# A change to a kernel

A Trainium2 kernel in Tile. Each change is traced through the code before it is run; then its result is given, and at the end why.

## The inputs

From the reference program:

~~~python
D_MODEL = 1024
BATCH = 1
SEQ = 1024
DEPTH = 1
CONV_WIDTH = D_MODEL
CONV_K = 3
HEAD_DIM = 64
N_Q_HEADS = 8
N_KV_HEADS = 2
GQA_GROUP = N_Q_HEADS // N_KV_HEADS
WINDOW = 128
BLOCK = WINDOW
ROPE_THETA = 10000.0
Q_WIDTH = N_Q_HEADS * HEAD_DIM
KV_WIDTH = N_KV_HEADS * HEAD_DIM
D_FF = 2816
FFN_CONV_K = 3
EPS = 1e-5
IN_SIZES = (CONV_WIDTH, CONV_WIDTH, CONV_WIDTH, Q_WIDTH, KV_WIDTH, KV_WIDTH, D_MODEL, D_MODEL)
IN_WIDTH = sum(IN_SIZES)
IN_SPLITS = tuple(int(c) for c in np.cumsum(IN_SIZES)[:-1])
kernel_name = "hybrid_shortconv_swa_sinks_convffn"
_drawn_inputs = setup_inputs
def setup_inputs(seed: int = 0) -> dict:
    key = jax.random.key(seed)
    ks = jax.random.split(key, 20)
    f32 = jnp.float32
    def nrm(k, shape, scale):
        return jax.random.normal(k, shape, f32) * scale
    x = jax.random.normal(ks[0], (BATCH, SEQ, D_MODEL), f32)
    positions = jnp.broadcast_to(jnp.arange(SEQ, dtype=jnp.int32), (BATCH, SEQ))
    return {
        "x": x,
        "positions": positions,
        "norm_mix_w": 1.0 + nrm(ks[1], (DEPTH, D_MODEL), 0.02),
        "w_in": nrm(ks[2], (DEPTH, D_MODEL, IN_WIDTH), D_MODEL ** -0.5),
        "b_in": nrm(ks[3], (DEPTH, IN_WIDTH), 0.02),
        "conv_mix_w": nrm(ks[4], (DEPTH, CONV_K, CONV_WIDTH), CONV_K ** -0.5),
        "w_conv_out": nrm(ks[5], (DEPTH, CONV_WIDTH, D_MODEL), CONV_WIDTH ** -0.5),
        "w_attn_out": nrm(ks[6], (DEPTH, Q_WIDTH, D_MODEL), Q_WIDTH ** -0.5),
        "b_attn_out": nrm(ks[7], (DEPTH, D_MODEL), 0.02),
        "sinks": nrm(ks[8], (DEPTH, N_Q_HEADS), 1.0),
        "w_mix_out": nrm(ks[9], (DEPTH, D_MODEL, D_MODEL), D_MODEL ** -0.5),
        "norm_ffn_w": 1.0 + nrm(ks[10], (DEPTH, D_MODEL), 0.02),
        "w_ffn_up": nrm(ks[11], (DEPTH, D_MODEL, 2 * D_FF), D_MODEL ** -0.5),
        "ffn_conv_w": nrm(ks[12], (DEPTH, FFN_CONV_K, D_FF), FFN_CONV_K ** -0.5),
        "ffn_conv_b": nrm(ks[13], (DEPTH, D_FF), 0.02),
        "w_ffn_down": nrm(ks[14], (DEPTH, D_FF, D_MODEL), D_FF ** -0.5),
        "norm_final_w": 1.0 + nrm(ks[15], (D_MODEL,), 0.02),
    }
def setup_inputs(seed=0):
    import zlib
    import numpy as np
    out = dict(_drawn_inputs(seed))
    spreads = {}
    factors = {'norm_mix_w': 2.783,
     'b_attn_out': 44.096,
     'sinks': 64.0,
     'norm_ffn_w': 12.652,
     'ffn_conv_b': 17.574,
     'norm_final_w': 8.172,
     'b_in': 3.464}
    for name, (base, spread) in spreads.items():
        noise = np.random.default_rng([zlib.crc32(name.encode()), seed]).standard_normal(out[name].shape)
        drawn = base * np.exp(spread * noise) if base else spread * noise
        out[name] = __import__('jax').numpy.asarray(drawn.astype(out[name].dtype))
    for name, factor in factors.items():
        out[name] = (out[name] * factor).astype(out[name].dtype)
    return out
~~~

## The kernel

This version passes the check below.

~~~python
from contextlib import ExitStack
import numpy as np
import concourse.bass as bass
import concourse.tile as tile
from concourse import mybir
from concourse._compat import with_exitstack
F32 = mybir.dt.float32
F32R = mybir.dt.float32r
I32 = mybir.dt.int32
AF = mybir.ActivationFunctionType
ALU = mybir.AluOpType
P = 128
D = 1024
T = 1024
KC = D // P
NT = T // P
DFF = 2816
NF = DFF // P
NG = NF // 2
HD = 64
WIN = 128
EPS = 1e-5
N_ACT = 16
N_TMP = 2
N_WARM = (16, 2, 5)
SCALE = HD ** -0.5
MAGIC = 12582912.0
TWO_PI = 6.283185307179586
NEG = -3.0e38
COL_BIN = 0
COL_CW = COL_BIN + 46
COL_BAO = COL_CW + 24
COL_FW = COL_BAO + 8
COL_FB = COL_FW + 3 * NF
COL_SINK = COL_FB + NF
N_COL = COL_SINK + 8
CST_ID = 0
CST_FREQ = 128
CST_MASK = CST_FREQ + 32
N_CST = CST_MASK + 512
U_Q, U_K, U_V = 0, 4, 5
U_C, U_X, U_B = 6, 14, 22
U_GC, U_GA = 30, 38
def pieces_of_inv_two_pi(n):
    from fractions import Fraction
    rest = 1 / (2 * Fraction(314159265358979323846264338327950288419716939937510, 10 ** 50))
    out = []
    for _ in range(n):
        e = 0
        while rest * Fraction(2) ** e < 2 ** 11:
            e += 1
        k = int(rest * Fraction(2) ** e)
        out.append(float(Fraction(k) / Fraction(2) ** e))
        rest -= Fraction(k) / Fraction(2) ** e
    return out
@with_exitstack
def hybrid_kernel(ctx, tc, x, pos, cst, pcol, norms, w_in, w_ao, w_co, w_mix, w_up, w_down, out):
    nc = tc.nc
    const = ctx.enter_context(tc.tile_pool(name="const", bufs=1))
    big = ctx.enter_context(tc.tile_pool(name="big", bufs=1))
    midp = ctx.enter_context(tc.tile_pool(name="midp", bufs=2))
    actp = ctx.enter_context(tc.tile_pool(name="actp", bufs=N_ACT))
    tmpp = ctx.enter_context(tc.tile_pool(name="tmpp", bufs=N_TMP))
    rawp = ctx.enter_context(tc.tile_pool(name="rawp", bufs=2))
    wp = ctx.enter_context(tc.tile_pool(name="wp", bufs=3))
    small = ctx.enter_context(tc.tile_pool(name="small", bufs=3))
    psum = ctx.enter_context(tc.tile_pool(name="psum", bufs=4, space=bass.MemoryType.PSUM))
    def act(name, dt=F32, shape=(P, T)):
        return actp.tile(list(shape), dt, name=name, tag="act")
    def tmp(name, dt=F32, shape=(P, T)):
        return tmpp.tile(list(shape), dt, name=name, tag="tmp")
    def mid(name, dt=F32, shape=(P, 4, T)):
        return midp.tile(list(shape), dt, name=name, tag="mid")
    def ps(name, shape=(P, T)):
        return psum.tile(list(shape), F32, name=name, tag="mm")
    cst_sb = const.tile([P, N_CST], F32, name="cst_sb")
    pcol_sb = const.tile([P, N_COL], F32, name="pcol_sb")
    ident = cst_sb[:, CST_ID:CST_ID + P]
    masks = [cst_sb[:, CST_MASK + 256 * i:CST_MASK + 256 * (i + 1)] for i in range(2)]
    eps = const.tile([P, 1], F32, name="eps")
    def pc(i):
        return pcol_sb[:, i:i + 1]
    def norm_weights(i):
        wb = act(f"nw{i}")
        tc.keep_in_program_order(nc.scalar.dma_start(wb, norms[i:i + 1, :].broadcast_to([P, D])))
        return wb
    def load_unit(src, name):
        raw = rawp.tile([P, 1024], F32, name=f"raw_{name}", tag="raw")
        nc.sync.dma_start(raw, src)
        return raw
    def split_unit(raw, name, spare=False, eng=None):
        if spare:
            hi, lo = act(f"wh_{name}", F32R), act(f"wl_{name}", F32R)
        else:
            hl = wp.tile([P, 2, 1024], F32R, name=f"w_{name}", tag="w")
            hi, lo = hl[:, 0], hl[:, 1]
        split(raw, hi, lo, eng)
        return hi, lo
    def unit(src, name, spare=False):
        return split_unit(load_unit(src, name), name, spare)
    def split(src, hi, lo, eng=None):
        first = nc.scalar.copy(hi, src)
        (eng or nc.vector).tensor_sub(lo, src, hi.bitcast(F32))
        return first
    def mm3(dst, ah, al, bh, bl, first, last):
        nc.tensor.matmul(dst, ah, bh, start=first, stop=False)
        nc.tensor.matmul(dst, ah, bl, start=False, stop=False)
        nc.tensor.matmul(dst, al, bh, start=False, stop=last)
    def rstd_of(sums, name):
        st = small.tile([P, 6], F32, name=f"st_{name}", tag="st")
        if len(sums) > 1:
            nc.vector.tensor_add(st[:, 0:1], sums[0], sums[1])
            sums = [st[:, 0:1]]
        nc.scalar.activation(st[:, 2:3], sums[0], AF.Sqrt, bias=eps, scale=1.0 / D)
        nc.vector.tensor_scalar(st[:, 1:2], sums[0], 1.0 / D, EPS, op0=ALU.mult, op1=ALU.add)
        nc.vector.reciprocal(st[:, 3:4], st[:, 2:3])
        nc.vector.scalar_tensor_tensor(st[:, 4:5], st[:, 3:4], st[:, 1:2], st[:, 3:4], op0=ALU.mult, op1=ALU.mult)
        nc.vector.tensor_scalar(st[:, 4:5], st[:, 4:5], -0.5, 1.5, op0=ALU.mult, op1=ALU.add)
        nc.vector.tensor_mul(st[:, 5:6], st[:, 3:4], st[:, 4:5])
        return st[:, 5:6]
    def square_sum(xt, junk, name):
        ss = small.tile([P, 1], F32, name=f"ss_{name}", tag="ss", bufs=4)
        nc.scalar.activation(junk, xt, AF.Square, accum_out=ss)
        return ss
    def norm_rows(xt, wb, name):
        y = act(f"y_{name}")
        r = rstd_of([square_sum(xt, y, name)], name)
        nc.vector.scalar_tensor_tensor(y, xt, r, wb, op0=ALU.mult, op1=ALU.mult)
        return y
    turned = {}
    def norm_cols(y, u, t, name, step=None):
        if step is not True:
            tp = turned[name] = ps(f"tp_{name}", (P, KC, P))
            for kc in range(KC):
                nc.tensor.transpose(tp[:, kc], y[:, kc * P:(kc + 1) * P], ident)
        if step is not False:
            cols = slice(t * P, (t + 1) * P)
            split(turned[name], u[:, 0, :, cols], u[:, 1, :, cols])
    def gemm_part(acc, w, u, cols, kcs=range(KC)):
        for kc in kcs:
            f = slice(kc * P, (kc + 1) * P)
            mm3(acc[:, cols], w[0][:, f], w[1][:, f], u[:, 0, kc, cols], u[:, 1, kc, cols], kc == 0, kc == KC - 1)
    halves = [slice(h * 512, (h + 1) * 512) for h in range(2)]
    def gemm_feat(w, u, name):
        acc = ps(f"ps_{name}")
        for cols in halves:
            gemm_part(acc, w, u, cols)
        return acc
    def rope_angles():
        v = nc.vector
        c = pieces_of_inv_two_pi(5)
        rt = mid("rt")
        cost, sint = [rt[:, i].rearrange("p (t a b f) -> p t a b f", t=NT, a=2, b=2) for i in range(2)]
        ang, rr, f, acc, a1, ri = [rt[:, 2 + i // 4, (i % 4) * 256:(i % 4 + 1) * 256].rearrange("p (t f) -> p t f", t=NT) for i in range(6)]
        a1r, ri, a2 = a1.bitcast(F32R), ri.bitcast(I32), ang
        yield v.tensor_copy(posf, posi)
        yield v.tensor_mul(ang, posf.unsqueeze(2).broadcast_to([P, NT, 32]),
                           cst_sb[:, CST_FREQ:CST_FREQ + 32].unsqueeze(1).broadcast_to([P, NT, 32]))
        yield v.tensor_copy(a1r, ang)
        yield v.tensor_sub(ang, ang, a1)
        yield v.tensor_scalar_mul(f, a1, c[0])
        yield v.tensor_copy(ri, f)
        yield v.tensor_copy(rr, ri)
        yield v.tensor_sub(acc, f, rr)
        v = nc.gpsimd
        for a, ci in ((a2, c[0]), (a1, c[1]), (a2, c[1]), (a1, c[2])):
            yield v.tensor_scalar_mul(f, a, ci)
            yield v.tensor_scalar_add(rr, f, MAGIC)
            yield v.tensor_scalar_sub(rr, rr, MAGIC)
            yield v.tensor_sub(f, f, rr)
            yield v.tensor_add(acc, acc, f)
        v = nc.vector
        for a, ci in ((a2, c[2]), (a1, c[3]), (a2, c[3]), (a1, c[4])):
            yield v.scalar_tensor_tensor(acc, a, ci, acc, op0=ALU.mult, op1=ALU.add)
        yield v.tensor_scalar_add(f, acc, MAGIC)
        yield v.tensor_scalar_sub(f, f, MAGIC)
        yield v.tensor_sub(ang, acc, f)
        yield v.tensor_scalar_add(acc, acc, 0.25)
        yield v.tensor_scalar_add(f, acc, MAGIC)
        yield v.tensor_scalar_sub(f, f, MAGIC)
        yield v.tensor_sub(rr, acc, f)
        for i in range(2):
            for dst, src, sign in ((cost, rr, 1), (sint, ang, 2 * i - 1)):
                nc.scalar.activation(dst[:, :, :, i], src.unsqueeze(2).broadcast_to([P, NT, 2, 32]), AF.Sin, scale=sign * TWO_PI)
        tables.extend([cost, sint])
    def turn_on(n=99):
        for _ in zip(range(n), angles):
            pass
    def rope_table(src, name):
        tp = ps(f"tp_{name}", (P, NT, P))
        for t in range(NT):
            nc.tensor.transpose(tp[:, t], src[:, t].rearrange("p a b f -> p (a b f)"), ident)
        dst = act(name)
        nc.scalar.copy(dst, tp.rearrange("p t q -> p (t q)"))
        return dst
    posi = const.tile([P, NT], I32, name="posi")
    warm = const.tile([P, 1], F32, name="warm")
    posf = const.tile([P, NT], F32, name="posf")
    u = big.tile([P, 2, KC, T], F32R, name="u1", tag="u")
    tables = []
    angles = rope_angles()
    xts, ys, early, ps_early = {}, {}, {}, {}
    zero = const.tile([P, 512], mybir.dt.bfloat16, name="zero")
    def keep_warm(n):
        z = ps("warm_up", (P, 512))
        for _ in range(n):
            nc.tensor.matmul(z, zero[:, :P], zero, start=True, stop=True)
    def load_x(t):
        xts[t] = act(f"x_{t}")
        nc.sync.dma_start(xts[t], x[t * P:(t + 1) * P, :])
    def rows_of(t):
        ys[t] = norm_rows(xts[t], wb, f"a{t}")
    def cols_of(t, step=None):
        norm_cols(ys[t], u, t, f"a{t}", step)
    def part(name, qt):
        if qt == 0:
            ps_early[name] = ps(f"ps_{name}")
        cols = slice(qt * 256, (qt + 1) * 256)
        for a, b in ((0, 0), (1, 0), (0, 1)):
            for kc in range(KC):
                f = slice(kc * P, (kc + 1) * P)
                nc.tensor.matmul(ps_early[name][:, cols], early[name][a][:, f], u[:, b, kc, cols],
                                 start=(a + b + kc) == 0, stop=b == 1 and kc == KC - 1)
    with tc.manual_schedule(engines={mybir.EngineType.PE, mybir.EngineType.Activation, mybir.EngineType.DVE, mybir.EngineType.SP, mybir.EngineType.Pool}):
        nc.vector.memset(eps, EPS)
        nc.scalar.activation(warm, eps, AF.Sqrt)
        nc.gpsimd.memset(zero, 0.0)
        keep_warm(N_WARM[0])
        load_x(0)
        nc.scalar.dma_start(posi, pos)
        nc.scalar.dma_start(cst_sb[:, CST_FREQ:CST_MASK], cst[:, CST_FREQ:CST_MASK])
        wb = act("nw0")
        nc.sync.dma_start(wb, norms[0:1, :].broadcast_to([P, D]))
        load_x(1)
        nc.sync.dma_start(cst_sb[:, :CST_FREQ], cst[:, :CST_FREQ])
        raw_k = load_unit(w_in[U_K], "k")
        load_x(2)
        load_x(3)
        raw_q0 = load_unit(w_in[U_Q], "q0")
        load_x(4)
        turn_on(2)
        rows_of(0)
        turn_on(1)
        rows_of(1)
        cols_of(0, False)
        keep_warm(N_WARM[1])
        cols_of(0, True)
        early["k"] = split_unit(raw_k, "k", eng=nc.gpsimd)
        turn_on(5)
        cols_of(1)
        keep_warm(N_WARM[2])
        raw_q1 = load_unit(w_in[U_Q + 1], "q1")
        load_x(5)
        load_x(6)
        load_x(7)
        nc.sync.dma_start(pcol_sb, pcol)
        nc.sync.dma_start(cst_sb[:, CST_MASK:], cst[:, CST_MASK:])
        rows_of(2)
        turn_on(20)
        early["q0"] = split_unit(raw_q0, "q0")
        rows_of(3)
        part("k", 0)
        cols_of(2)
        early["q1"] = split_unit(raw_q1, "q1")
        rows_of(4)
        part("q0", 0)
        cols_of(3)
        rows_of(5)
        part("q1", 0)
        part("k", 1)
        cols_of(4)
        rows_of(6)
        part("q0", 1)
        cols_of(5)
        rows_of(7)
        turn_on(4)
        part("q1", 1)
        part("k", 2)
        cols_of(6)
        turn_on(7)
        part("q0", 2)
        cols_of(7)
        turn_on()
        part("q1", 2)
        part("k", 3)
        table_cos = rope_table(tables[0], "cos")
        w_q2 = unit(w_in[U_Q + 2], "q2")
        part("q0", 3)
        table_sin = rope_table(tables[1], "sin")
        part("q1", 3)
    def rope_load(acc, col, name):
        r, sw = act(f"r_{name}"), act(f"sw_{name}")
        nc.scalar.activation(r, acc, AF.Identity, bias=pc(col))
        for b in range(4):
            o = b ^ 1
            nc.gpsimd.dma_start(sw[b * 32:(b + 1) * 32], r[o * 32:(o + 1) * 32])
        return r, sw, name
    def rope(part):
        r, sw, name = part
        q = tmp(f"q_{name}")
        nc.vector.tensor_mul(q, r, cos)
        nc.vector.tensor_mul(sw, sw, sin)
        nc.vector.tensor_add(q, q, sw)
        return q
    own = [slice(0, HD), slice(HD, P)]
    other = [own[1], own[0]]
    qs = [mid(f"qs{g}", F32R) for g in range(2)]
    ks = [act(f"ks{g}", F32R) for g in range(2)]
    kl = act("kl", F32R)
    def rope_keys(part):
        k = rope(part)
        for g in range(2):
            split(k[own[g]], ks[g][own[g]], kl[own[g]])
        for g in range(2):
            nc.vector.tensor_copy(ks[g][other[g]], ks[g][own[g]].bitcast(F32))
    def rope_queries(part, c):
        q = rope(part)
        for g in range(2):
            split(q[own[g]], qs[g][own[g], c], qs[g][other[g], c])
    turn = {"k": rope_load(ps_early["k"], COL_BIN + U_K, "k")}
    for i in range(2):
        turn[i] = rope_load(ps_early[f"q{i}"], COL_BIN + U_Q + i, f"q{i}")
    cos, sin = table_cos, table_sin
    ps_q2 = gemm_feat(w_q2, u, "q2")
    rope_keys(turn["k"])
    turn[2] = rope_load(ps_q2, COL_BIN + U_Q + 2, "q2")
    for i in range(2):
        rope_queries(turn[i], i)
    turn[3] = rope_load(gemm_feat(unit(w_in[U_Q + 3], "q3"), u, "q3"), COL_BIN + U_Q + 3, "q3")
    for i in range(2, 4):
        rope_queries(turn[i], i)
    pv = gemm_feat(unit(w_in[U_V], "v"), u, "v")
    vraw = act("vraw")
    nc.scalar.activation(vraw, pv, AF.Identity, bias=pc(COL_BIN + U_V))
    steps = [(n, g) for n in range(NT) for g in range(2)]
    fillers = [(U_GA + j, act) for j in range(8)] + [(U_C, tmp), (U_X, None)]
    filled = [None] * len(fillers)
    w_fill, ps_fill = {}, {}
    def fill_split(f, raw):
        w_fill[f] = split_unit(raw, f"fill{f}")
    def fill_part(f, h, kcs):
        if h == 0 and kcs[0] == 0:
            ps_fill[f] = ps(f"ps_fill{f}")
        gemm_part(ps_fill[f], w_fill[f], u, halves[h], kcs)
    def fill_evict(f):
        col, alloc = fillers[f]
        filled[f] = alloc(f"fill{f}")
        return nc.scalar.activation(filled[f], ps_fill[f], AF.Identity, bias=pc(COL_BIN + col))
    class Step:
        def __init__(self, i):
            self.n, self.g = steps[i]
            self.name = f"{self.n}{self.g}"
            self.queries = slice(self.n * P, (self.n + 1) * P)
        def scores(self):
            rows, g = own[self.g], self.g
            w0 = max(0, self.n - 1) * P
            kc = slice(w0, w0 + 256)
            self.s = ps(f"s{self.name}", (P, 4, 256))
            for c in range(4):
                nc.tensor.matmul(self.s[:, c], qs[g][:, c, self.queries], ks[g][:, kc], start=True, stop=False)
                nc.tensor.matmul(self.s[:, c], qs[g][rows, c, self.queries], kl[rows, kc], start=False, stop=True)
        def maxima(self):
            self.p = tmp(f"p{self.name}", F32, (P, 4, 256))
            self.st = st = small.tile([P, 5, 4], F32, name=f"sm{self.name}", tag="sm")
            for c in range(4):
                nc.vector.tensor_tensor_reduce(
                    out=self.p[:, c], in0=self.s[:, c], in1=masks[0 if self.n == 0 else 1], scale=SCALE,
                    scalar=pc(COL_SINK + 4 * self.g + c), op0=ALU.add, op1=ALU.max, accum_out=st[:, 0, c:c + 1])
            nc.vector.tensor_scalar_mul(st[:, 1], st[:, 0], -1.0)
            nc.vector.tensor_add(st[:, 3], st[:, 1], pcol_sb[:, COL_SINK + 4 * self.g:COL_SINK + 4 * self.g + 4])
        def exps(self):
            p, st = self.p, self.st
            for c in range(4):
                nc.scalar.activation(p[:, c], p[:, c], AF.Exp, bias=st[:, 1, c:c + 1], accum_out=st[:, 2, c:c + 1])
            nc.scalar.activation(st[:, 4], st[:, 3], AF.Exp)
        def norms(self):
            p, st = self.p, self.st
            nc.vector.tensor_add(st[:, 2], st[:, 2], st[:, 4])
            nc.vector.reciprocal(st[:, 3], st[:, 2])
            nc.vector.tensor_mul(p, p, st[:, 3].unsqueeze(2).broadcast_to([P, 4, 256]))
        def turn(self):
            self.pt = pt = ps(f"pt{self.name}", (P, 2, 4, P))
            for k2 in range(2):
                for c in range(4):
                    nc.tensor.transpose(pt[:, k2, c], self.p[:, c, k2 * P:(k2 + 1) * P], ident)
        def split(self):
            self.hl = [act(f"p{x}{self.name}", F32R, (P, 2, 4, P)) for x in "hl"]
            split(self.pt, *self.hl)
        def values(self):
            n0 = max(0, self.n - 1)
            self.o = ps(f"o{self.name}", (P, 4, P))
            for i in range(4):
                nc.tensor.matmul(self.o, vs[self.g][:, n0 + i // 2], self.hl[i % 2][:, i // 2], start=i == 0, stop=i == 3)
        def rest(self):
            self.os = act(f"os{self.name}", F32, (P, 4, P))
            r = other[self.g]
            return nc.scalar.copy(self.os[r], self.o[r])
        def total(self):
            r = own[self.g]
            nc.vector.tensor_add(self.os[r], self.o[r], self.os[other[self.g]])
        def store(self):
            r = own[self.g]
            return split(self.os[r], qs[0][r, :, self.queries], qs[1][r, :, self.queries])
    for f in range(2):
        fill_split(f, load_unit(w_in[U_GA + f], f"fill{f}"))
    fill_part(0, 0, range(KC))
    fill_part(0, 1, range(KC))
    tv = ps("tv", (P, NT, P))
    for t in range(NT):
        nc.tensor.transpose(tv[:, t], vraw[:, t * P:(t + 1) * P], ident)
    vs = [act(f"vs{g}", F32R, (P, NT, P)) for g in range(2)]
    for g in range(2):
        split(tv[:, :, own[g]], vs[g][:, :, own[g]], vs[g][:, :, other[g]])
    tc.keep_in_program_order(nc.scalar.activation(warm, eps, AF.Exp))
    raws = {}
    with tc.manual_schedule(engines={mybir.EngineType.PE, mybir.EngineType.Activation, mybir.EngineType.DVE}):
        st = [Step(i) for i in range(len(steps))]
        fill_part(1, 0, range(KC))
        st[0].scores()
        fill_evict(0)
        st[0].maxima()
        fill_part(1, 1, range(KC))
        st[0].exps()
        st[0].norms()
        fill_split(2, load_unit(w_in[U_GA + 2], "fill2"))
        for i, step in enumerate(st):
            nxt = st[i + 1] if i + 1 < len(st) else None
            prev = st[i - 1] if i else None
            f, h = 2 + i // 2, i % 2
            if h == 0 and f + 1 < len(fillers):
                raws[f + 1] = load_unit(w_in[fillers[f + 1][0]], f"fill{f + 1}")
            if nxt:
                nxt.scores()
            if h == 0:
                fill_evict(f - 1)
            if prev:
                prev.rest()
            step.turn()
            if nxt:
                nxt.maxima()
            if prev:
                prev.total()
            step.split()
            if nxt:
                nxt.exps()
            fill_part(f, h, range(KC))
            if nxt is st[-1]:
                nxt.norms()
            if prev:
                prev.store()
            if nxt and nxt is not st[-1]:
                nxt.norms()
            if f + 1 in raws and h == 1:
                fill_split(f + 1, raws[f + 1])
            if i == len(st) - 3:
                raw_ao = [load_unit(w_ao[q], f"ao{q}") for q in range(2)]
            if i == len(st) - 1:
                wa = [split_unit(raw_ao[0], "ao0")]
            step.values()
        st[-1].rest()
        st[-1].total()
        after_attention = st[-1].store().ins
        wa.append(split_unit(raw_ao[1], "ao1"))
    gas = filled[:8]
    def conv_c(i):
        c = tmp(f"c{i}")
        nc.scalar.activation(c, gemm_feat(unit(w_in[U_C + i], f"c{i}"), u, f"c{i}"), AF.Identity, bias=pc(COL_BIN + U_C + i))
        return c
    def conv_x(i, c, px=None):
        if px is None:
            px = gemm_feat(unit(w_in[U_X + i], f"x{i}"), u, f"x{i}")
        nc.vector.scalar_tensor_tensor(c, px, pc(COL_BIN + U_X + i), c, op0=ALU.add, op1=ALU.mult)
        t = tmp(f"cv{i}")
        nc.vector.tensor_scalar_mul(t, c, pc(COL_CW + 2 * 8 + i))
        nc.vector.scalar_tensor_tensor(t[:, 1:], c[:, :-1], pc(COL_CW + 8 + i), t[:, 1:], op0=ALU.mult, op1=ALU.add)
        nc.vector.scalar_tensor_tensor(t[:, 2:], c[:, :-2], pc(COL_CW + i), t[:, 2:], op0=ALU.mult, op1=ALU.add)
        return t
    def conv_b(i, t, z):
        pb = gemm_feat(unit(w_in[U_B + i], f"b{i}"), u, f"b{i}")
        nc.vector.scalar_tensor_tensor(t, pb, pc(COL_BIN + U_B + i), t, op0=ALU.add, op1=ALU.mult)
        split(t, z[:, i % 2, 0], z[:, i % 2, 1])
    t_0 = conv_x(0, filled[8], ps_fill[9])
    ms = gas
    for q in range(4):
        if q > 1:
            wa.append(unit(w_ao[q], f"ao{q}"))
        for jj in range(2):
            j = 2 * q + jj
            with tc.issue_after(after_attention):
                nc.scalar.activation(gas[j], gas[j], AF.Sigmoid)
            ya = ps(f"ya{j}")
            for cols in halves:
                for c in range(4):
                    f = slice((jj * 4 + c) * P, (jj * 4 + c + 1) * P)
                    mm3(ya[:, cols], wa[q][0][:, f], wa[q][1][:, f], qs[0][:, c, cols], qs[1][:, c, cols], c == 0, c == 3)
            nc.vector.scalar_tensor_tensor(ms[j], ya, pc(COL_BAO + j), gas[j], op0=ALU.add, op1=ALU.mult)
    ycs = [None] * 8
    zs = [None] * 4
    def conv_out(gr, hc):
        wc = unit(w_co[gr, hc], f"co{gr}{hc}")
        z = zs[gr]
        for jj in range(4):
            j = 4 * hc + jj
            yp = ps(f"yp{gr}{j}")
            for cols in halves:
                for k2 in range(2):
                    f = slice(k2 * 512 + jj * P, k2 * 512 + (jj + 1) * P)
                    mm3(yp[:, cols], wc[0][:, f], wc[1][:, f], z[:, k2, 0, cols], z[:, k2, 1, cols], k2 == 0, k2 == 1)
            if gr == 0:
                ycs[j] = act(f"yc{j}")
                nc.vector.tensor_copy(ycs[j], yp)
            else:
                nc.vector.tensor_add(ycs[j], yp, ycs[j])
    for gr in range(4):
        z = zs[gr] = mid(f"z{gr}", F32R, (P, 2, 2, T))
        if gr == 0:
            t = t_0
        else:
            c = conv_c(2 * gr)
            conv_out(gr - 1, 0)
            t = conv_x(2 * gr, c)
            conv_out(gr - 1, 1)
        conv_b(2 * gr, t, z)
        c = conv_c(2 * gr + 1)
        t = conv_x(2 * gr + 1, c)
        conv_b(2 * gr + 1, t, z)
    merged = []
    def gate_conv(j):
        gs = tmp(f"gc{j}")
        nc.scalar.activation(gs, gemm_feat(unit(w_in[U_GC + j], f"gc{j}"), u, f"gc{j}"), AF.Sigmoid, bias=pc(COL_BIN + U_GC + j))
        return gs
    def merge(j, gs):
        nc.vector.tensor_mul(gs, gs, ycs[j])
        nc.vector.tensor_add(gs, gs, ms[j])
        hi, lo = act(f"mh{j}", F32R), act(f"ml{j}", F32R)
        split(gs, hi, lo)
        merged.append((hi, lo))
    def token_tile(pairs, wts, t, name):
        yp = ps(f"{name}_{t}")
        tok = slice(t * P, (t + 1) * P)
        for hc in range(2):
            dst = yp[:, hc * 512:(hc + 1) * 512]
            for k, (hi, lo) in enumerate(pairs):
                wh, wl = wts[k // 2][hc]
                f = slice((k % 2) * 512, (k % 2 + 1) * 512)
                mm3(dst, hi[:, tok], lo[:, tok], wh[:, f], wl[:, f], k == 0, k == len(pairs) - 1)
        return yp
    def token_weights(w, gr, name, spare=False):
        return [unit(w[gr, hc], f"{name}{gr}{hc}", spare) for hc in range(2)]
    x1 = [None] * NT
    def add_first(t, yp):
        if t % 4 == 0:
            x1m = mid(f"x1_{t // 4}")
            for i in range(4):
                x1[t + i] = x1m[:, i]
        xr = tmp(f"xr{t}")
        tc.keep_in_program_order(nc.sync.dma_start(xr, x[t * P:(t + 1) * P, :]))
        nc.vector.tensor_add(x1[t], yp, xr)
    def add_next(t, yp):
        nc.vector.tensor_add(x1[t], yp, x1[t])
    def token_group(pairs, w, gr, name, add):
        wts = [token_weights(w, gr, name)]
        for t in range(NT):
            add(t, token_tile(pairs, wts, t, f"{name}p{gr}"))
    gs = gate_conv(0)
    conv_out(3, 0)
    gs1 = gate_conv(1)
    conv_out(3, 1)
    merge(0, gs)
    merge(1, gs1)
    for j in range(2, 4):
        merge(j, gate_conv(j))
    token_group(merged[0:2], w_mix, 0, "mx", add_first)
    for j in range(4, 6):
        merge(j, gate_conv(j))
    for j in range(6, 8):
        merge(j, gate_conv(j))
    tc.keep_in_program_order(nc.scalar.activation(warm, eps, AF.Sqrt))
    token_group(merged[2:4], w_mix, 1, "mx", add_next)
    wb = norm_weights(1)
    u2 = big.tile([P, 2, KC, T], F32R, name="u2", tag="u")
    wts = [token_weights(w_mix, 2, "mx", True), token_weights(w_mix, 3, "mx")]
    w_up0 = unit(w_up[0], "up0")
    for t in range(NT):
        add_next(t, token_tile(merged[4:8], wts, t, "mxp2"))
        ys[t] = norm_rows(x1[t], wb, f"b{t}")
        if t > 1:
            norm_cols(ys[t - 2], u2, t - 2, f"b{t - 2}")
    ps_up0, ps_ug0 = ps("ps_up0"), ps("ps_ug0")
    gemm_part(ps_up0, w_up0, u2, halves[0])
    norm_cols(ys[6], u2, 6, "b6")
    w_ug0 = unit(w_up[1], "ug0")
    gemm_part(ps_ug0, w_ug0, u2, halves[0], range(0, 4))
    norm_cols(ys[7], u2, 7, "b7")
    gemm_part(ps_ug0, w_ug0, u2, halves[0], range(4, 8))
    gemm_part(ps_up0, w_up0, u2, halves[1])
    gemm_part(ps_ug0, w_ug0, u2, halves[1])
    def conv_silu(i, pa):
        t = tmp(f"fa{i}")
        nc.scalar.activation(t, pa, AF.Identity, bias=pc(COL_FB + i), scale=pc(COL_FW + 2 * NF + i))
        nc.vector.scalar_tensor_tensor(t[:, 1:], pa[:, :-1], pc(COL_FW + NF + i), t[:, 1:], op0=ALU.mult, op1=ALU.add)
        nc.vector.scalar_tensor_tensor(t[:, 2:], pa[:, :-2], pc(COL_FW + i), t[:, 2:], op0=ALU.mult, op1=ALU.add)
        nc.scalar.activation(t, t, AF.Silu)
        return t
    def gate_up(i, t, pg=None):
        if pg is None:
            pg = gemm_feat(unit(w_up[2 * i + 1], f"ug{i}"), u2, f"ug{i}")
        nc.vector.tensor_mul(t, pg, t)
        hi, lo = act(f"hh{i}", F32R), act(f"hl{i}", F32R)
        split(t, hi, lo)
        return hi, lo
    def up(i):
        return gemm_feat(unit(w_up[2 * i], f"up{i}"), u2, f"up{i}")
    hs = [None] * NF
    for gr in range(NG):
        a = conv_silu(2 * gr, ps_up0 if gr == 0 else up(2 * gr))
        if 0 < gr < NG - 1:
            token_group(hs[2 * gr - 2:2 * gr], w_down, gr - 1, "dn", add_next)
        hs[2 * gr] = gate_up(2 * gr, a, ps_ug0 if gr == 0 else None)
        a = conv_silu(2 * gr + 1, up(2 * gr + 1))
        if gr == NG - 1:
            w_ug = unit(w_up[2 * NF - 1], f"ug{NF - 1}")
            wts = [token_weights(w_down, NG - 2, "dn", True)]
            wb = norm_weights(2)
            hs[NF - 1] = gate_up(NF - 1, a, gemm_feat(w_ug, u2, f"ug{NF - 1}"))
        else:
            hs[2 * gr + 1] = gate_up(2 * gr + 1, a)
    wts.append(token_weights(w_down, NG - 1, "dn"))
    squares = act("squares")
    for t in range(NT):
        rows = slice(t * P, (t + 1) * P)
        last = t == NT - 1
        pieces = [slice(0, 512), slice(512, 768), slice(768, D)] if last else [slice(0, D)]
        y = act(f"y_f{t}")
        yp = None if last else token_tile(hs[NF - 4:], wts, t, "dnp")
        sums = []
        for i, cols in enumerate(pieces):
            if last:
                yp = ps(f"dnp_{t}{i}", (P, cols.stop - cols.start))
                for k, (hi, lo) in enumerate(hs[NF - 4:]):
                    wh, wl = wts[k // 2][cols.start // 512]
                    f = slice((k % 2) * 512 + cols.start % 512, (k % 2) * 512 + (cols.stop - 1) % 512 + 1)
                    mm3(yp, hi[:, rows], lo[:, rows], wh[:, f], wl[:, f], k == 0, k == 3)
            nc.vector.tensor_add(x1[t][:, cols], yp, x1[t][:, cols])
            sums.append(square_sum(x1[t][:, cols], squares[:, cols], f"f{t}{i}"))
            if i == 1:
                nc.vector.tensor_add(sums[0], sums[0], sums.pop())
            nc.vector.tensor_mul(y[:, cols], x1[t][:, cols], wb[:, cols])
        r = rstd_of(sums, f"f{t}")
        if last:
            nc.scalar.mul(y[:, halves[0]], y[:, halves[0]], r)
            nc.sync.dma_start(out[rows, halves[0]], y[:, halves[0]])
            nc.vector.tensor_scalar_mul(y[:, halves[1]], y[:, halves[1]], r)
            nc.scalar.dma_start(out[rows, halves[1]], y[:, halves[1]])
        else:
            nc.scalar.mul(y, y, r)
            nc.sync.dma_start(out[rows, :], y)
def _units_of_columns(w, starts):
    cols = np.concatenate([np.asarray(s) for s in starts])
    v = w[:, cols].reshape(KC, P, len(starts), P)
    return np.ascontiguousarray(v.transpose(2, 1, 0, 3)).reshape(len(starts), P, KC * P)
def _units_of_row_pairs(w):
    n = w.shape[0] // (2 * P)
    v = w.reshape(n, 2, P, 2, 512)
    return np.ascontiguousarray(v.transpose(0, 3, 2, 1, 4)).reshape(n, 2, P, 1024)
def _layout(x, positions, norm_mix_w, w_in, b_in, conv_mix_w, w_conv_out, w_attn_out, b_attn_out, sinks,
            w_mix_out, norm_ffn_w, w_ffn_up, ffn_conv_w, ffn_conv_b, w_ffn_down, norm_final_w):
    a = np.arange
    q0, k0 = 3 * D, 3 * D + 512
    starts = [np.concatenate([q0 + c * HD + a(HD), q0 + (4 + c) * HD + a(HD)]) for c in range(4)]
    starts += [k0 + a(P), k0 + P + a(P)]
    for base in (D, 2 * D, 0, k0 + 2 * P, k0 + 2 * P + D):
        starts += [base + j * P + a(P) for j in range(8)]
    win = _units_of_columns(w_in[0], starts)
    rows = np.concatenate([np.concatenate([c * HD + a(HD), (4 + c) * HD + a(HD)]) for c in range(4)])
    wao = w_attn_out[0][rows].reshape(4, P, 4, 2, P).transpose(2, 1, 3, 0, 4)
    ups = []
    for i in range(NF):
        ups += [i * P + a(P), DFF + i * P + a(P)]
    cols = [
        b_in[0][np.stack(starts, 1)],
        conv_mix_w[0].reshape(3 * 8, P).T,
        b_attn_out[0].reshape(8, P).T,
        ffn_conv_w[0].reshape(3 * NF, P).T,
        ffn_conv_b[0].reshape(NF, P).T,
        np.broadcast_to(sinks[0][None, :], (P, 8)),
    ]
    cst = np.zeros((P, N_CST), np.float32)
    cst[:, CST_ID:CST_ID + P] = np.eye(P, dtype=np.float32)
    q, k = a(P)[:, None], a(256)[None, :]
    cst[:, CST_MASK:CST_MASK + 256] = np.where(k <= q, 0.0, NEG)
    rel = q + P - k
    cst[:, CST_MASK + 256:CST_MASK + 512] = np.where((rel >= 0) & (rel < WIN), 0.0, NEG)
    expo = -(2.0 * a(32)) / HD
    cst[:, CST_FREQ:CST_FREQ + 32] = np.power(10000.0, expo).astype(np.float32)
    return {
        "x": x[0],
        "pos": positions.reshape(NT, P).T,
        "cst": cst,
        "pcol": np.concatenate(cols, axis=1),
        "norms": np.stack([norm_mix_w[0], norm_ffn_w[0], norm_final_w]),
        "w_in": win,
        "w_ao": wao.reshape(4, P, 1024),
        "w_co": _units_of_row_pairs(w_conv_out[0]),
        "w_mix": _units_of_row_pairs(w_mix_out[0]),
        "w_up": _units_of_columns(w_ffn_up[0], ups),
        "w_down": _units_of_row_pairs(w_ffn_down[0]),
    }
def kernel(**inputs):
    import concourse.bacc as _bacc
    from concourse.bass_utils import run_bass_kernel_spmd as _run
    laid = _layout(**{n: np.asarray(v) for n, v in inputs.items()})
    nc = _bacc.Bacc("TRN2", target_bir_lowering=False, num_devices=1)
    arrays, args = {}, []
    for name, v in laid.items():
        v = np.ascontiguousarray(v)
        arrays[f"in_{name}"] = v
        args.append(nc.dram_tensor(f"in_{name}", v.shape, mybir.dt.from_np(v.dtype), kind="ExternalInput").ap())
    args.append(nc.dram_tensor("out_0", (T, D), F32, kind="ExternalOutput").ap())
    with tile.TileContext(nc, schedule_with_timeline_sim=True) as tc:
        hybrid_kernel(tc, *args)
    r = _run(nc, [arrays], core_ids=[0])
    return np.asarray(r.results[0]["out_0"]).reshape(1, T, D)
~~~

## The check

Each version is built for the chip and then run in the instruction-level simulator with its race detector on. The run must end, and the outputs must be finite and agree with the reference within bounds. A version can fail by a data race, a semaphore race, a deadlock, NaN or inf, wrong values, a read of memory that it has not written, or a refusal by the build. The simulator fills memory that was never written with NaN and refuses most reads of bytes that still belong to an earlier tile. Tile gives a tile its slot at its first write; tiles of one tag take their slots in the order in which the code first writes them, while other ready work may be reordered; a deadlock over slots is found when the kernel is built.

## Change 1, to the kernel above

~~~diff
--- before.py
+++ after.py
@@ -57,14 +57,15 @@
 def hybrid_kernel(ctx, tc, x, pos, cst, pcol, norms, w_in, w_ao, w_co, w_mix, w_up, w_down, out):
     nc = tc.nc
     const = ctx.enter_context(tc.tile_pool(name="const", bufs=1))
-    big = ctx.enter_context(tc.tile_pool(name="big", bufs=1))
-    midp = ctx.enter_context(tc.tile_pool(name="midp", bufs=2))
+    small = ctx.enter_context(tc.tile_pool(name="small", bufs=3))
     actp = ctx.enter_context(tc.tile_pool(name="actp", bufs=N_ACT))
     tmpp = ctx.enter_context(tc.tile_pool(name="tmpp", bufs=N_TMP))
     rawp = ctx.enter_context(tc.tile_pool(name="rawp", bufs=2))
-    wp = ctx.enter_context(tc.tile_pool(name="wp", bufs=3))
-    small = ctx.enter_context(tc.tile_pool(name="small", bufs=3))
     psum = ctx.enter_context(tc.tile_pool(name="psum", bufs=4, space=bass.MemoryType.PSUM))
+    dram = ctx.enter_context(tc.tile_pool(name="dram", bufs=1, space=bass.MemoryType.DRAM))
+    midp = tc.alloc_tile_pool(name="midp", bufs=2)
+    wp = tc.alloc_tile_pool(name="wp", bufs=3)
+    big = tc.alloc_tile_pool(name="big", bufs=1, side="right")
     def act(name, dt=F32, shape=(P, T)):
         return actp.tile(list(shape), dt, name=name, tag="act")
     def tmp(name, dt=F32, shape=(P, T)):
@@ -578,76 +579,205 @@
     tc.keep_in_program_order(nc.scalar.activation(warm, eps, AF.Sqrt))
     token_group(merged[2:4], w_mix, 1, "mx", add_next)
     wb = norm_weights(1)
-    u2 = big.tile([P, 2, KC, T], F32R, name="u2", tag="u")
+    big.release()
+    blka = tc.alloc_tile_pool(name="blka", bufs=8, side="right", reuse_waits="tile")
+    xsp = dram.tile([NT, P, D], F32, name="xsp")
+    hsp = dram.tile([NF, P, T], F32, name="hsp")
+    def blk(pool, name, dt=F32R, shape=(P, 4, 512)):
+        return pool.tile(list(shape), dt, name=name, tag="blk")
+    uf = {}
+    bs = {}
+    def rows2(t):
+        ys[t] = norm_rows(x1[t], wb, f"b{t}")
+        nc.gpsimd.dma_start(xsp[t], x1[t])
+    def cols2(t):
+        th, cols = t // 4, slice(t % 4 * P, (t % 4 + 1) * P)
+        tp = ps(f"tp_b{t}", (P, KC, P))
+        for kc in range(KC):
+            nc.tensor.transpose(tp[:, kc], ys[t][:, kc * P:(kc + 1) * P], ident)
+        for kh in range(2):
+            if (kh, th) not in uf:
+                uf[kh, th] = blk(blka, f"uf{kh}{th}", F32)
+            nc.scalar.copy(uf[kh, th][:, :, cols], tp[:, kh * 4:(kh + 1) * 4])
+    def parts_of(pool, key, name):
+        if key not in bs:
+            bs[key] = blk(pool, f"b{name}h"), blk(pool, f"b{name}l")
+        return bs[key]
+    def block_parts(pool, key, src, cols, name):
+        hi, lo = parts_of(pool, key, name)
+        split(src, hi[:, :, cols], lo[:, :, cols])
+    whole = slice(0, 512)
     wts = [token_weights(w_mix, 2, "mx", True), token_weights(w_mix, 3, "mx")]
-    w_up0 = unit(w_up[0], "up0")
+    raws_up, parts_up, sums_up = {}, {}, {}
+    where = {1: 0, 2: 1, 4: 2}
+    def load_up(p):
+        pools = (rawp, "raw") if p == 0 else (actp, "act")
+        raws_up[p] = [pools[0].tile([P, 2, 512], F32, name=f"ru{p}{i}", tag=pools[1]) for i in range(2)]
+        for i in range(2):
+            nc.sync.dma_start(raws_up[p][i], w_up[p, i])
+    def block_of(p, i):
+        return raws_up[p][i // 2][:, i % 2]
+    def sum_up(p, j, eng):
+        if p not in sums_up:
+            sums_up[p] = blk(blkb, f"su{p}", F32)
+        st = sums_up[p]
+        a, b = {1: (block_of(p, 3), block_of(p, 2)), 2: (st[:, 0], block_of(p, 0)),
+                3: (block_of(p, 0), block_of(p, 3)), 4: (st[:, 1], block_of(p, 1))}[j]
+        eng.tensor_add(st[:, j - 1], a, b)
+    def prep_up(p, q, eng=None):
+        eng = eng or nc.vector
+        for j in {6: (1, 2), 7: (3,), 3: (4,)}.get(q, ()):
+            sum_up(p, j, eng)
+        src = block_of(p, where[q]) if q in where else sums_up[p][:, {5: 0, 6: 1, 7: 2, 3: 3}[q]]
+        t = parts_up[p, q] = act(f"pu{p}{q}", F32R, (P, 2, 512))
+        split(src, t[:, 0], t[:, 1])
+    pz, pxy, tabs = {}, {}, {}
+    factor = {1: "11", 2: "21", 3: "22", 4: "t4", 5: "t1", 6: "t2", 7: "t3"}
+    def bank(p, q):
+        if q in (1, 2, 6):
+            if p not in pz:
+                pz[p] = ps(f"pz{p}", (P, 2, 512))
+            return pz[p][:, 0 if q < 6 else 1]
+        if p not in pxy:
+            pxy[p] = ps(f"pxy{p}", (P, 2, 512))
+        return pxy[p][:, 0 if q in (7, 4) else 1]
+    def product(p, q):
+        dst, w, (bh, bl) = bank(p, q), parts_up[p, q], bs[factor[q]]
+        more = q in (2, 4, 3)
+        for kc in range(4):
+            f = slice(kc * P, (kc + 1) * P)
+            first, last = kc == 0 and not more, kc == 3
+            for i, (a, b) in enumerate(((w[:, 0, f], bh), (w[:, 0, f], bl), (w[:, 1, f], bh))):
+                nc.tensor.matmul(dst, a, b[:, kc], start=first and i == 0, stop=last and i == 2, skip_group_check=more)
+    def after(p, q):
+        v = nc.vector
+        if q == 1:
+            tabs[p] = act(f"uv{p}", F32, (P, 2, 512)), rawp.tile([P, T], F32, name=f"ga{p}", tag="raw"), tmp(f"gt{p}")
+            nc.scalar.copy(tabs[p][0][:, 0], pz[p][:, 0])
+            return
+        uv, a, t = tabs[p]
+        if q == 6:
+            v.tensor_sub(uv[:, 0], pz[p][:, 1], uv[:, 0])
+        elif q == 7:
+            v.tensor_add(uv[:, 1], pxy[p][:, 0], uv[:, 0])
+        elif q == 5:
+            v.tensor_sub(a[:, 512:], uv[:, 1], pxy[p][:, 1])
+        elif q == 4:
+            v.tensor_add(a[:, :512], pxy[p][:, 0], uv[:, 0])
+            nc.scalar.activation(t, a, AF.Identity, bias=pc(COL_FB + p), scale=pc(COL_FW + 2 * NF + p))
+            v.scalar_tensor_tensor(t[:, 1:], a[:, :-1], pc(COL_FW + NF + p), t[:, 1:], op0=ALU.mult, op1=ALU.add)
+            v.scalar_tensor_tensor(t[:, 2:], a[:, :-2], pc(COL_FW + p), t[:, 2:], op0=ALU.mult, op1=ALU.add)
+            nc.scalar.activation(t, t, AF.Silu)
+        elif q == 3:
+            v.tensor_sub(uv[:, 0], pxy[p][:, 1], uv[:, 0])
+            v.tensor_mul(t[:, :512], pz[p][:, 0], t[:, :512])
+            v.tensor_mul(t[:, 512:], uv[:, 0], t[:, 512:])
+            nc.gpsimd.dma_start(hsp[p], t)
     for t in range(NT):
         add_next(t, token_tile(merged[4:8], wts, t, "mxp2"))
-        ys[t] = norm_rows(x1[t], wb, f"b{t}")
+        rows2(t)
         if t > 1:
-            norm_cols(ys[t - 2], u2, t - 2, f"b{t - 2}")
-    ps_up0, ps_ug0 = ps("ps_up0"), ps("ps_ug0")
-    gemm_part(ps_up0, w_up0, u2, halves[0])
-    norm_cols(ys[6], u2, 6, "b6")
-    w_ug0 = unit(w_up[1], "ug0")
-    gemm_part(ps_ug0, w_ug0, u2, halves[0], range(0, 4))
-    norm_cols(ys[7], u2, 7, "b7")
-    gemm_part(ps_ug0, w_ug0, u2, halves[0], range(4, 8))
-    gemm_part(ps_up0, w_up0, u2, halves[1])
-    gemm_part(ps_ug0, w_ug0, u2, halves[1])
-    def conv_silu(i, pa):
-        t = tmp(f"fa{i}")
-        nc.scalar.activation(t, pa, AF.Identity, bias=pc(COL_FB + i), scale=pc(COL_FW + 2 * NF + i))
-        nc.vector.scalar_tensor_tensor(t[:, 1:], pa[:, :-1], pc(COL_FW + NF + i), t[:, 1:], op0=ALU.mult, op1=ALU.add)
-        nc.vector.scalar_tensor_tensor(t[:, 2:], pa[:, :-2], pc(COL_FW + i), t[:, 2:], op0=ALU.mult, op1=ALU.add)
-        nc.scalar.activation(t, t, AF.Silu)
-        return t
-    def gate_up(i, t, pg=None):
-        if pg is None:
-            pg = gemm_feat(unit(w_up[2 * i + 1], f"ug{i}"), u2, f"ug{i}")
-        nc.vector.tensor_mul(t, pg, t)
-        hi, lo = act(f"hh{i}", F32R), act(f"hl{i}", F32R)
-        split(t, hi, lo)
-        return hi, lo
-    def up(i):
-        return gemm_feat(unit(w_up[2 * i], f"up{i}"), u2, f"up{i}")
-    hs = [None] * NF
-    for gr in range(NG):
-        a = conv_silu(2 * gr, ps_up0 if gr == 0 else up(2 * gr))
-        if 0 < gr < NG - 1:
-            token_group(hs[2 * gr - 2:2 * gr], w_down, gr - 1, "dn", add_next)
-        hs[2 * gr] = gate_up(2 * gr, a, ps_ug0 if gr == 0 else None)
-        a = conv_silu(2 * gr + 1, up(2 * gr + 1))
-        if gr == NG - 1:
-            w_ug = unit(w_up[2 * NF - 1], f"ug{NF - 1}")
-            wts = [token_weights(w_down, NG - 2, "dn", True)]
-            wb = norm_weights(2)
-            hs[NF - 1] = gate_up(NF - 1, a, gemm_feat(w_ug, u2, f"ug{NF - 1}"))
-        else:
-            hs[2 * gr + 1] = gate_up(2 * gr + 1, a)
-    wts.append(token_weights(w_down, NG - 1, "dn"))
+            cols2(t - 2)
+        if t == 4:
+            load_up(0)
+        if t == 6:
+            for kh, key in ((0, "11"), (1, "21")):
+                block_parts(blka, key, uf[kh, 0], whole, key)
+            prep_up(0, 1)
+            prep_up(0, 2)
+    wp.release()
+    midp.release()
+    blkb = tc.alloc_tile_pool(name="blkb", bufs=7, reuse_waits="tile")
+    tn = {}
+    def token_sums(h, eng):
+        c = slice(h * 256, (h + 1) * 256)
+        b11, b12, b21, b22 = [uf[k][:, :, c] for k in ((0, 0), (0, 1), (1, 0), (1, 1))]
+        tn[1, h] = tmp(f"tn1{h}", F32, (P, 4, 256))
+        tn[3, h] = act(f"tn3{h}", F32, (P, 4, 256))
+        eng.tensor_sub(tn[1, h], b11, b12)
+        yield block_parts(blkb, "t1", tn[1, h], c, "t1")
+        eng.tensor_add(tn[1, h], tn[1, h], b22)
+        yield block_parts(blkb, "t2", tn[1, h], c, "t2")
+        eng.tensor_sub(tn[3, h], b12, b22)
+        yield block_parts(blkb, "t3", tn[3, h], c, "t3")
+        eng.tensor_sub(tn[1, h], b21, tn[1, h])
+        yield block_parts(blka, "t4", tn[1, h], c, "t4")
+    g0, g1 = token_sums(0, nc.gpsimd), token_sums(1, nc.vector)
+    product(0, 1)
+    product(0, 2)
+    load_up(1)
+    after(0, 1)
+    cols2(6)
+    next(g0)
+    cols2(7)
+    prep_up(1, 1)
+    prep_up(1, 2)
+    product(1, 1)
+    product(1, 2)
+    next(g1)
+    next(g0)
+    next(g1)
+    after(1, 1)
+    prep_up(0, 6)
+    prep_up(1, 6)
+    load_up(2)
+    next(g0)
+    next(g1)
+    prep_up(0, 7)
+    prep_up(1, 7)
+    prep_up(0, 5)
+    prep_up(1, 5)
+    next(g0)
+    next(g1)
+    block_parts(blka, "22", uf[1, 1], whole, "22")
+    LEAD = 6
+    order = [(p, q) for q in (6, 7, 5, 4, 3) for p in range(2)]
+    order += [(p, q) for p in range(2, NF) for q in (1, 6, 7, 5, 4, 2, 3)]
+    made = set(parts_up)
+    with tc.manual_schedule(engines={mybir.EngineType.PE, mybir.EngineType.Activation, mybir.EngineType.DVE, mybir.EngineType.SP}):
+        for n, (p, q) in enumerate(order):
+            product(p, q)
+            if n:
+                after(*order[n - 1])
+            if n + LEAD < len(order):
+                p2, q2 = order[n + LEAD]
+                if q2 == 1 and p2 > 2:
+                    pass
+                if q2 == 7 and p2 + 1 < NF and p2 + 1 not in raws_up:
+                    load_up(p2 + 1)
+                if (p2, q2) not in made:
+                    prep_up(p2, q2)
+        after(*order[-1])
+    wb = norm_weights(2)
     squares = act("squares")
-    for t in range(NT):
+    KEEP = 5
+    def down_parts(c, half):
+        raw = act(f"rd{half}{c}")
+        nc.sync.dma_start(raw, w_down[c])
+        w = blk(blka, f"wd{half}{c}", F32R, (P, 2, T))
+        split(raw, w[:, 0], w[:, 1])
+        hr = rawp.tile([P, 512], F32, name=f"hr{half}{c}", tag="raw")
+        nc.sync.dma_start(hr, hsp[c, :, half * 512:(half + 1) * 512])
+        h = act(f"hp{half}{c}", F32R, (P, 2, 512))
+        split(hr, h[:, 0], h[:, 1])
+        return h, w
+    def down_products(yp, i, c, hc, part):
+        h, w = part
+        tok = slice(i * P, (i + 1) * P)
+        mm3(yp[:, hc * 512:(hc + 1) * 512], h[:, 0, tok], h[:, 1, tok], w[:, 0, hc * 512:(hc + 1) * 512],
+            w[:, 1, hc * 512:(hc + 1) * 512], c == 0, c == NF - 1)
+    def finish(t, yp, pieces, products):
         rows = slice(t * P, (t + 1) * P)
-        last = t == NT - 1
-        pieces = [slice(0, 512), slice(512, 768), slice(768, D)] if last else [slice(0, D)]
-        y = act(f"y_f{t}")
-        yp = None if last else token_tile(hs[NF - 4:], wts, t, "dnp")
+        xt, y = tmp(f"xt{t}"), act(f"y_f{t}")
+        nc.sync.dma_start(xt, xsp[t])
         sums = []
         for i, cols in enumerate(pieces):
-            if last:
-                yp = ps(f"dnp_{t}{i}", (P, cols.stop - cols.start))
-                for k, (hi, lo) in enumerate(hs[NF - 4:]):
-                    wh, wl = wts[k // 2][cols.start // 512]
-                    f = slice((k % 2) * 512 + cols.start % 512, (k % 2) * 512 + (cols.stop - 1) % 512 + 1)
-                    mm3(yp, hi[:, rows], lo[:, rows], wh[:, f], wl[:, f], k == 0, k == 3)
-            nc.vector.tensor_add(x1[t][:, cols], yp, x1[t][:, cols])
-            sums.append(square_sum(x1[t][:, cols], squares[:, cols], f"f{t}{i}"))
-            if i == 1:
-                nc.vector.tensor_add(sums[0], sums[0], sums.pop())
-            nc.vector.tensor_mul(y[:, cols], x1[t][:, cols], wb[:, cols])
+            products(cols)
+            nc.vector.tensor_add(xt[:, cols], yp[:, cols], xt[:, cols])
+            sums.append(square_sum(xt[:, cols], squares[:, cols], f"f{t}{i}"))
+            nc.vector.tensor_mul(y[:, cols], xt[:, cols], wb[:, cols])
         r = rstd_of(sums, f"f{t}")
-        if last:
+        if t == NT - 1:
             nc.scalar.mul(y[:, halves[0]], y[:, halves[0]], r)
             nc.sync.dma_start(out[rows, halves[0]], y[:, halves[0]])
             nc.vector.tensor_scalar_mul(y[:, halves[1]], y[:, halves[1]], r)
@@ -655,6 +785,23 @@
         else:
             nc.scalar.mul(y, y, r)
             nc.sync.dma_start(out[rows, :], y)
+    for half in range(2):
+        yps = [ps(f"dnp{half}{i}") for i in range(4)]
+        for c in range(NF - KEEP):
+            part = down_parts(c, half)
+            for i in range(4):
+                for hc in range(2):
+                    down_products(yps[i], i, c, hc, part)
+        kept = [(c, down_parts(c, half)) for c in range(NF - KEEP, NF)]
+        for i in range(4):
+            last = half == 1 and i == 3
+            def products(cols):
+                for hc in range(cols.start // 512, cols.stop // 512):
+                    for c, part in kept:
+                        down_products(yps[i], i, c, hc, part)
+            finish(half * 4 + i, yps[i], halves if last else [slice(0, D)], products)
+    blkb.release()
+    blka.release()
 def _units_of_columns(w, starts):
     cols = np.concatenate([np.asarray(s) for s in starts])
     v = w[:, cols].reshape(KC, P, len(starts), P)
@@ -674,9 +821,8 @@
     win = _units_of_columns(w_in[0], starts)
     rows = np.concatenate([np.concatenate([c * HD + a(HD), (4 + c) * HD + a(HD)]) for c in range(4)])
     wao = w_attn_out[0][rows].reshape(4, P, 4, 2, P).transpose(2, 1, 3, 0, 4)
-    ups = []
-    for i in range(NF):
-        ups += [i * P + a(P), DFF + i * P + a(P)]
+    wu = np.stack([w_ffn_up[0][:, DFF:], w_ffn_up[0][:, :DFF]]).reshape(2, 2, 4, P, NF, P)
+    wu = np.stack([wu[0, 0], wu[0, 1], wu[1, 1], wu[1, 0]]).reshape(2, 2, 4, P, NF, P)
     cols = [
         b_in[0][np.stack(starts, 1)],
         conv_mix_w[0].reshape(3 * 8, P).T,
@@ -703,8 +849,8 @@
         "w_ao": wao.reshape(4, P, 1024),
         "w_co": _units_of_row_pairs(w_conv_out[0]),
         "w_mix": _units_of_row_pairs(w_mix_out[0]),
-        "w_up": _units_of_columns(w_ffn_up[0], ups),
-        "w_down": _units_of_row_pairs(w_ffn_down[0]),
+        "w_up": wu.transpose(4, 0, 3, 1, 2, 5).reshape(NF, 2, P, 2, 512),
+        "w_down": w_ffn_down[0].reshape(NF, P, D),
     }
 def kernel(**inputs):
     import concourse.bacc as _bacc
~~~

### Trace

1. The hunks, in order.
 - Pools: `midp`, `wp`, `big` become `alloc_tile_pool`, with `big` on the right side. A DRAM pool is added and `small` moves up.
 - FFN: `big` is replaced by `blka` (tag `blk`, 8 slots). `u2` is replaced by the F32 blocks `uf` and split blocks `bs`. `x1` is spilled to `xsp`, hidden rows to `hsp`.
 - Up projection: a seven-product 2x2 scheme with `prep_up`, `product`, `after`. PSUM tiles `pz`, `pxy` hold two banks each.
 - `wp` and `midp` are released; `blkb` (tag `blk`, 7 slots) takes their place.
 - Tail: the down projection runs by token half, with `finish` reading `xsp`.
 - Layout: `w_up` becomes `(NF, 2, P, 2, 512)` and `w_down` becomes `(NF, P, D)`.

2. Space. `big` held 2*8*1024*4 = 65536 bytes per partition. A `blk` tile is 4*512*4 = 8192 bytes, so `blka` takes 8*8192 = 65536. `midp` plus `wp` held 32768 + 24576 = 57344 bytes, and `blkb` takes 7*8192 = 57344. Each new pool fills exactly what was released. `wp` and `midp` were the last left-side pools and are released in reverse order. The new DRAM tiles take no SBUF. Space closes.

3. Layout. The stacked blocks are 0 = gate/k0, 1 = gate/k1, 2 = up/k1, 3 = up/k0. The transpose `(4, 0, 3, 1, 2, 5)` gives feature block, pair, partition, block in pair, kc, column. `raws_up[p][i // 2][:, i % 2]` reads them back under the same numbers, and each block is [128, 512]. This closes.

4. Algebra. With A11, A12 the gate blocks and A21, A22 the up blocks, the sums are S1 = A21+A22, S2 = S1+A11, S3 = A11+A21, S4 = S2+A12. The token sums are t1 = b11-b12, t2 = t1+b22, t3 = b12-b22, t4 = b21-t2. The products are P1 = A11·b11, P2 = A12·b21, P3 = S4·b22, P4 = A22·t4, P5 = S1·t1, P6 = S2·t2, P7 = S3·t3.
 The required combinations are U = P6-P1, up/first = U+P7+P4, up/second = U+P7-P5, gate/first = P1+P2, gate/second = P5+P3-U. `after` computes these if `uv[:, 0]` holds P1 alone at q = 1.

5. Banks. `bank` places q = 1 and 2 in `pz[p][:, 0]`, q = 6 in `pz[p][:, 1]`, q = 7 and 4 in `pxy[p][:, 0]`, q = 5 and 3 in `pxy[p][:, 1]`. Products 2, 4 and 3 have `more` true and so no start. By the Trainium skill's PSUM page, a matmul without `first_mm` adds where the written bit is set, so q = 2 adds onto P1 in place. Each half tile is its own 2 KiB bank, so one start does not clear the other half's bits.

6. Is P1 copied before P2 is added? For p >= 2 the order is 1, 6, 7, 5, 4, 2, 3. `after(p, 1)` follows `product(p, 6)`, well before `product(p, 2)`, so it copies P1. For p = 0 the lines are `product(0, 1)`, `product(0, 2)`, `load_up(1)`, `after(0, 1)`. The copy `nc.scalar.copy(tabs[p][0][:, 0], pz[p][:, 0])` is traced after both products and depends on the later writes, so it takes P1+P2. The same holds for p = 1. `after(0, 6)` then forms P6-P1-P2. Feature blocks 0 and 1, 256 of 2816 features, get wrong up values and a wrong second gate half. This is a value fault if the kernel builds and runs.

7. Slots in `blka`, in order of first write. `cols2(0)` writes `uf00`, `uf10`; `cols2(4)`, at loop trip t = 6, writes `uf01`, `uf11`. The same trip then writes the hi and lo tiles of "11" and "21". That is eight tiles in eight slots. Four more follow: t4 hi, t4 lo, "22" hi, "22" lo.
 - `uf00` is last read by the first step of both `token_sums` halves, giving a slot for t4 hi.
 - `uf01` (b12) is last read by the third step of both halves, giving a slot for t4 lo.
 - `uf10` (b21) is last read by `eng.tensor_sub(tn[1, h], b21, tn[1, h])` in the fourth step, giving a slot for "22" hi.

8. Which slot does "22" lo get? The four tiles of "11" and "21" serve products 1 and 2 up to p = 21. t4 serves every q = 4. "22" hi is live. The eighth slot holds `uf11`, which `block_parts(blka, "22", uf[1, 1], whole, "22")` passes as `src`. The split is `nc.scalar.copy(hi, src)` followed by `tensor_sub(lo, src, hi.bitcast(F32))`. The instruction that first writes lo also reads `uf11`, so `uf11` can be released only after it. Nine tiles must be live in eight slots.

9. Can reordering free another slot first? The tiles of "11" and "21" need `product(21, 1)` and `product(21, 2)`. PE is in the manual schedule, and those follow `product(0, 3)`, which reads both tiles of `bs["22"]`. t4 is likewise held until the last `product(21, 4)`. So "22" lo waits for a release that waits for "22" lo. No order of the remaining work breaks this cycle. The option `reuse_waits="tile"` is not defined in the printed lines; nothing shown gives the pool a ninth slot.

10. `blkb` for comparison. First writes are t1 (two tiles), t2 (two), `su0`, `su1`, then t3 (two): eight tiles in seven slots. t3 lo needs `su0` back, and that is last read by `prep_up(0, 3)`, issued at n = 2 of the manual loop. On DVE it follows `after(1, 6)`, which needs only t2 and `su1`. This shortage might resolve if the scheduler runs that far ahead of t3 lo; whether it may is not settled by the printed lines. Step 9 does not depend on it.

11. Remaining places. The spills `nc.gpsimd.dma_start(xsp[t], x1[t])` and `nc.gpsimd.dma_start(hsp[p], t)` are written before `finish` and `down_parts` read them under the same names, and Tile orders tracked tile accesses. The four `yps` tiles of a half fill the four PSUM slots. In `down_products`, start is at c = 0 and stop at c = 21 for each bank. The matmul operands are F32R in SBUF and the outputs 512 wide. GpSimd's `tensor_sub` and `tensor_add` use SBUF operands only. No further fault appears here.

12. Ranking. The slot cycle in `blka` holds on every schedule and is met at build time, before any value exists. The P1+P2 copy of step 6 would give wrong values, but only in a kernel that got through the build. The `blkb` shortage is a second, possible, block. The forecast is a deadlock over slots, with "22" lo waiting on `uf11`.

Verdict before the run: it deadlocks (chance of passing: 3 in 100).

### Result

The version deadlocked.

~~~text
DeadlockException: Deadlock detected!
Tile b22l_5631 (needed by I-5633, InstTensorTensor from kernel.py::104) is waiting for a slot of tag 'blk' of pool 'blka' (bufs=8); all of that tag's slots are held by b11h_5406, b11l_5407, b21h_5410, b21l_5411, b22h_5630, bt4h_5623, bt4l_5624, uf11_5404.
If the tiles on a line above must be live at the same time, raise bufs= for their tag or give some of them another tag.
  line 866, in kernel: with tile.TileContext(nc, schedule_with_timeline_sim=True) as tc:
~~~

## Trying a fix

Step 8 found it: b22l waits on uf11, its own source, while b11, b21, b22h and bt4 hold the other seven blka slots. The repair must copy uf11 out before the split. Step 6's premature product 2 and step 10's su0 shortage are mended too.

~~~diff
--- before.py
+++ after.py
@@ -705,7 +705,7 @@
     g0, g1 = token_sums(0, nc.gpsimd), token_sums(1, nc.vector)
     product(0, 1)
-    product(0, 2)
     load_up(1)
     after(0, 1)
+    product(0, 2)
     cols2(6)
     next(g0)
@@ -714,21 +714,26 @@
     prep_up(1, 2)
     product(1, 1)
-    product(1, 2)
     next(g1)
     next(g0)
     next(g1)
     after(1, 1)
+    product(1, 2)
     prep_up(0, 6)
     prep_up(1, 6)
     load_up(2)
+    prep_up(0, 7)
+    prep_up(0, 5)
+    prep_up(0, 3)
     next(g0)
     next(g1)
-    prep_up(0, 7)
     prep_up(1, 7)
-    prep_up(0, 5)
     prep_up(1, 5)
     next(g0)
     next(g1)
-    block_parts(blka, "22", uf[1, 1], whole, "22")
+    b22 = [tmp(f"b22c{h}", F32, (P, 4, 256)) for h in range(2)]
+    for h in range(2):
+        nc.vector.tensor_copy(b22[h], uf[1, 1][:, :, h * 256:(h + 1) * 256])
+    for h in range(2):
+        block_parts(blka, "22", b22[h], slice(h * 256, (h + 1) * 256), "22")
     LEAD = 6
     order = [(p, q) for q in (6, 7, 5, 4, 3) for p in range(2)]
~~~

Both halves of uf11 move to the two tmp slots that tn1 gives up after its fourth step, so b22l can take uf11's slot. P1 is copied before P2 is added, and su0 has its last reader before t3 lo. No space is added. The early pu03 keeps the counted act tiles within 16. The remaining risk lies in pool reuse and in the down projection, which the deadlock hid. Chance of passing: 77 in 100.

The patched version passed the check.

The run confirms the three mends together: the build closes and the values agree; the patched version was not run on a chip. The patch cures the slot cycle. Copying `uf11` out is one repair and not, as the try says, the one that must be made: the message also names more slots or another tag for one of the tiles, where the space allows it. The patch costs two DVE copies, and `product(0, 2)` and `product(1, 2)` now wait for the P1 copies. No run tested a hunk alone, so neither the step 6 fault nor the need to move `prep_up(0, 3)` ahead of t3 is proven by a run.

## Why change 1 failed

The rule comes from the code and the message: a slot comes back only after the last use of its tile, so the instruction that first writes a new tile cannot free that tile's slot by its own read. Before the change this place could not meet it: `norm_cols` split PSUM tiles straight into `u2`, one tile that held both parts, so the source and the result of that split did not share a tag.

On a chip. The build stops while the instructions are being ordered, so no program exists and nothing reaches a chip.

The trace in hindsight. Step 8 decided it. The result settles the doubt in step 9 about `reuse_waits="tile"`: it supplied no ninth slot. Step 10 stays open, since the message names no `blkb` tile; in the patched version `prep_up(0, 3)` comes before t3, so `su0` has had its last reader by then, and t1, t2, `su1` and t3 are seven tiles in seven slots. Step 6's value fault was never run by itself; the patched version does not have it, because `after(0, 1)` and `after(1, 1)` now precede `product(0, 2)` and `product(1, 2)`.

To carry over. When an instruction first writes a tile of a tag that may have no free slot, list the live tiles of that tag at that point. At least one of them must be able to have its last use before that write, by reordering if need be; a use in the writing instruction itself, or in one that waits for it, frees nothing in time.
